# A change to a kernel

A Trainium2 kernel in raw Bass. Each change is traced through the code before it is run; then its result is given, and at the end why.

## The inputs

From the reference program:

~~~python
D_MODEL = 1024
BATCH = 1
SEQ = 1024
DEPTH = 1
D_MIX = D_MODEL
D_CONV = D_MIX // 2
CONV_GROUPS = 8
D_GLA = D_MIX - D_CONV
GLA_HEADS = 4
HEAD_V = D_GLA // GLA_HEADS
HEAD_K = HEAD_V // 2
D_GLA_K = GLA_HEADS * HEAD_K
GATE_RANK = 16
GATE_NORMALIZER = 16.0
CHUNK = 64
D_FF = 2816
CONV_WIDTH = 3
EPS = 1e-6
SPLIT_SIZES = (D_CONV, D_CONV, D_CONV,
               D_GLA_K, D_GLA_K, D_GLA, D_GLA,
               GATE_RANK, GATE_RANK)
D_IN = sum(SPLIT_SIZES)
N_MIXERS = 2
RMS_EPS = 1e-6
MLA_HEADS = 8
QK_NOPE_DIM = 128
QK_ROPE_DIM = 64
V_HEAD_DIM = 128
Q_LORA_RANK = 384
KV_LORA_RANK = 256
ROPE_THETA = 10000.0
Q_BLOCK = 128
MLA_WIDTH = MLA_HEADS * V_HEAD_DIM
MLA_QK_DIM = QK_NOPE_DIM + QK_ROPE_DIM
MLA_IN_WIDTH = Q_LORA_RANK + KV_LORA_RANK + QK_ROPE_DIM + MLA_WIDTH
HYENA_WIDTH = D_MODEL
HYENA_ORDER = 2
SHORT_CONV = 3
POS_EMB_DIM = 33
POS_BANDS = (POS_EMB_DIM - 1) // 2
FILTER_HIDDEN = 64
N_DIRS = 2
DECAY_TARGET = 1e-2
FAST_DECAY_PCT = 0.3
def setup_inputs(seed=0):
    out = dict(first_inputs(seed))
    for name, value in second_inputs(seed + 1).items():
        if name != "x":
            out[name + "_2"] = value
    return out
def setup_inputs(seed=0):
    import zlib
    import numpy as np
    out = dict(_drawn_inputs(seed))
    spreads = {}
    factors = {'gate_bias_fwd': 4.613,
     'gate_bias_bwd': 4.299,
     'l0_norm_2': 8.0,
     'l0_q_norm_2': 8.0,
     'l0_kv_norm_2': 8.0,
     'final_norm_2': 5.9}
    for name, (base, spread) in spreads.items():
        noise = np.random.default_rng([zlib.crc32(name.encode()), seed]).standard_normal(out[name].shape)
        drawn = base * np.exp(spread * noise) if base else spread * noise
        out[name] = jnp.asarray(drawn.astype(out[name].dtype))
    for name, factor in factors.items():
        out[name] = (out[name] * factor).astype(out[name].dtype)
    return out
~~~

## The kernel

This version passes the check below. Parts that the changes do not touch are left out, as marked.

~~~python
from contextlib import ExitStack
import concourse.bass as bass
from concourse import mybir
ACT = mybir.ActivationFunctionType
ALU = mybir.AluOpType
AX = mybir.AxisListType
F32 = mybir.dt.float32
F32R = mybir.dt.float32r
U8 = mybir.dt.uint8
P = 128
T = 1024
HT = 512
D = 1024
KT = D // P
# ... lines 15 to 17 left out
HEADS = 4
CH = 64
NCH = T // CH
DMA = 16
EPS = 1e-6
MH = 8
ROPE = 64
QR, KVR = 384, 256
# ... lines 26 to 31 left out
U_OUT = 25
U_FF = 33
U_LOOP = U_FF + 4
# ... lines 35 to 41 left out
C_HN = C_CN + CT
C_BIAS = C_HN + 1
# ... lines 44 to 47 left out
def block_kernel(nc, xT, w_units, cols, w_gate, cos_t, sin_t, ident_t, mask_t, outT):
    ctx = ExitStack()
    with ctx:
        def sem(name):
            return ctx.enter_context(nc.semaphore(name))
        def sb(name, shape, dt=F32):
            return ctx.enter_context(nc.sbuf_tensor(name, shape, dt))
# ... lines 55 to 60 left out
        gates = nc.dram_tensor("gates", (MH, P, T), F32, kind="Internal").ap()
        heads = nc.dram_tensor("heads", (MH, P, T), F32, kind="Internal").ap()
# ... lines 63 to 69 stand in the diff
        wl = sb("wl", [P, RING, 8, P], F32R)
        rstd = sb("rstd", [P, T])
        root = sb("root", [P, T])
        sq = sb("sq", [P, 2, T])
        stat = sb("stat", [P, 4, 4])
# ... lines 75 to 78 left out
        qd, kd, vt, _s, scf, scb, ty, qk1 = over(
            ("qd", [P, T], F32), ("kd", [P, T], F32), ("vt", [P, T], F32), ("pad1", [P, T], F32),
            ("scf", [P, HT], F32), ("scb", [P, HT], F32), ("ty", [P, T], F32), ("qk1", [P, 2, T], F32))
        yo, = over(("yo", [P, KT, T], F32))
# ... lines 83 to 87 left out
        ybh, ybl, qk0, ko, kot, vv, spv1 = over(
# ... lines 89 to 98 left out
        _y, _z, spv0, sc0, dec = over(
# ... lines 100 to 104 left out
        kph, kpl, cost, sint, cl, cq, acc = over(
            ("kph", [P, T], F32R), ("kpl", [P, T], F32R), ("cost", [P, T], F32), ("sint", [P, T], F32),
            ("cl", [P, CT, T], F32R), ("cq", [P, CT, T], F32), ("acc", [P, T], F32))
        _a, _b, knh, knl, rope, qhi = over(
            ("pad6", [P, 4, T], F32), ("pad7", [P, CT, T], F32), ("knh", [P, 2, T], F32R),
            ("knl", [P, 2, T], F32R), ("rope", [P, 2, HT], F32), ("qhi", [P, HT], F32R))
# ... lines 111 to 116 stand in the diff
            return psum[:, 2 * n:2 * n + 2, :].rearrange("p a b -> p (a b)")
        def head_parts(k):
# ... lines 119 to 128 left out
        unit_done = sem("unit_done")
        col_in, const_in, x_in = sem("col_in"), sem("const_in"), [sem(f"x_in{k}") for k in range(KT)]
        ones_set, m01_set, pad_set = sem("ones_set"), sem("m01_set"), sem("pad_set")
        mask_set = sem("mask_set")
        h_hi, h_lo, sq_ready, sq_used = sem("h_hi"), sem("h_lo"), sem("sq_ready"), sem("sq_used")
        root_ready, rstd_ready, evac = sem("root_ready"), sem("rstd_ready"), sem("evac")
        go_silu, spilled = sem("go_silu"), [sem(f"spilled{j}") for j in range(3)]
        gate_done, gate_fn, la_ready, cum_ready = sem("gate_done"), sem("gate_fn"), sem("la_ready"), sem("cum_ready")
        prod_ready, conv_mid, conv_sum = sem("prod_ready"), sem("conv_mid"), sem("conv_sum")
        ya_hi, ya_lo = sem("ya_hi"), sem("ya_lo")
        q_in, k_in, v_in, g_in = sem("q_in"), sem("k_in"), sem("v_in"), sem("g_in")
        exp_q, exp_k, to_last, exp_last = sem("exp_q"), sem("exp_k"), sem("to_last"), sem("exp_last")
        qi_ready, ki_ready, to_first = sem("qi_ready"), sem("ki_ready"), sem("to_first")
        kout_ready = sem("kout_ready")
        kt_done, vt_done, kot_ready, vv_ready = sem("kt_done"), sem("vt_done"), sem("kot_ready"), sem("vv_ready")
        kv_done, state_step, sc_done, sc_masked = sem("kv_done"), sem("state_step"), sem("sc_done"), sem("sc_masked")
        sc_ready, o_done, osq_ready, osum_done = sem("sc_ready"), sem("o_done"), sem("osq_ready"), sem("osum_done")
        oroot, o_norm, yb_hi, yb_lo = sem("oroot"), sem("o_norm"), sem("yb_hi"), sem("yb_lo")
        acc_step, half_sum, half_root, half_rstd = sem("acc_step"), sem("half_sum"), sem("half_root"), sem("half_rstd")
        half_tile, norm_sum = sem("half_tile"), sem("norm_sum")
        xr_in, res_scaled, res_ready, res_out = [sem("xr_in0"), sem("xr_in1")], sem("res_scaled"), sem("res_ready"), sem("res_out")
        yo_zero, up_evac, tap_sum = sem("yo_zero"), sem("up_evac"), sem("tap_sum")
# ... lines 151 to 153 left out
        csq_ready, cacc_step, csum_done, c_root, c_rstd = sem("csq_ready"), sem("cacc_step"), sem("csum_done"), sem("c_root"), sem("c_rstd")
# ... lines 155 to 170 left out
        PIECES = (
            ((1, 0, "N1", 6), (2, 0, "R1", 7), (2, 1, "V0", 7), (3, 0, "V1", 6), (3, 1, "K0", 7), (4, 0, "V2", 6),
# ... lines 173 to 178 stand in the diff
            for j, (at, where, kind, bk) in enumerate(PIECES[par]):
                if (at, where) == (step, place) and not (last and par and kind in AHEAD):
                    before = max((k + 1 for k in range(j) if PIECES[par][k][3] == bk), default=bk - 7)
                    found.append((base + j, kind, bk, base + before))
            return found
        def first_banks(number):
# ... lines 185 to 189 left out
        def _(sync):
# ... lines 191 to 218 left out
            for h in range(1, HEADS):
                sync.wait_ge(o_norm, 3 * h)
# ... lines 221 to 225 left out
            for k in range(KT):
                sync.wait_ge(fin_half, k + 1)
                sync.dma_start(outT[k, :, 0:HT], y3[:, k, 0:HT]).then_inc(out_half, DMA)
            sync.wait_ge(out_half, KT * DMA)
# ... lines 230 to 236 stand in the diff
            pool.memset(chunks[0:CH, :, 0:1], 0.0).then_inc(m01_set, 1)
            pool.wait_ge(m01_set, 2)
            pool.memset(chunks[CH:P, :, CH - 1:CH], 0.0).then_inc(m01_set, 1)
            pool.wait_ge(m01_set, 3)
            def split(u, s, slot_, loaded, used):
                pool.wait_ge(w_loaded[s], loaded)
                if used is not None:
                    pool.wait_ge(unit_done, used)
                pool.tensor_tensor(wh[:, slot_], wstage[:, s], ones[:, :].unsqueeze(1).to_broadcast([P, 8, P]),
                                   ALU.mult).then_inc(w_high, 1)
# ... lines 247 to 261 left out
            for h in range(1, HEADS):
                c3 = cum[:, h, :].rearrange("p (n c) -> p n c", c=CH)
                ko3 = ko[:, :].rearrange("p (n c) -> p n c", c=CH)
                pool.wait_ge(cum_ready, 2 * h + 2)
                pool.wait_ge(kt_done, h)
                pool.wait_ge(*((w_split, U_OUT + RING) if h == 1 else (ki_ready, h)))
                for rows, last, signal in ((slice(0, CH), CH - 1, to_first), (slice(CH, P), 0, to_last)):
                    pool.tensor_tensor(ko3[rows], c3[rows, :, last:last + 1].to_broadcast([CH, NCH, CH]),
                                       c3[rows], ALU.subtract).then_inc(signal, 1)
                    pool.wait_ge(to_first, h)
                pool.wait_ge(k_in, 2 * DMA * (h + 1))
                pool.wait_ge(exp_last, h + 1)
                pool.tensor_tensor(ko[:, :], kd[:, :], ko[:, :], ALU.mult).then_inc(kout_ready, 1)
# ... lines 275 to 281 stand in the diff
            for u in range(U_OUT + RING, (U_OUT // 6 + 1) * 6):
                split_one(u)
            def add_tiles(n):
                for k in range(1, KT):
                    pool.wait_ge(sq_ready, n * KT + k + 1)
                    pool.tensor_tensor(root[:, :], root[:, :], sq[:, k % 2, :], ALU.add).then_inc(sq_used, 1)
# ... lines 288 to 303 left out
        def _(pe):
# ... lines 305 to 325 left out
            def sums(out, x, start=True, stop=True):
                for half in range(2):
                    t = slice(half * HT, half * HT + HT)
                    mm = pe.matmul(out[:, t], ones[:, :], x[:, t], start=start, stop=stop)
                return mm
# ... lines 331 to 382 left out
            def gla_scores(h, s):
                qi, ki = ((qk0, qk1)[h % 2][:, n, :] for n in range(2))
# ... lines 385 to 387 left out
                for n in range(4):
                    tok = slice((4 * s + n) * P, (4 * s + n + 1) * P)
                    for way in range(2):
                        rows = slice(CH * way, CH * way + CH)
                        mm = pe.matmul(bank(2 + way)[:, n * P:(n + 1) * P], ki[rows, tok], qi[rows, tok],
                                       start=True, stop=True)
                mm.then_inc(sc_done, 1)
            def gla_output(h):
# ... lines 396 to 402 stand in the diff
                    pe.matmul(slot(0)[:, tok], vv[:, h % 2, tok], sc[:, tok], start=n % 4 == 0, stop=False,
                              skip_group_check=True)
                    for c in (2 * n, 2 * n + 1):
                        tok = slice(c * CH, (c + 1) * CH)
                        mm = pe.matmul(slot(0)[:, tok], spv[:, c, :], qi[:, tok], start=False,
                                       stop=c % 8 == 7, skip_group_check=True)
# ... lines 409 to 415 stand in the diff
                pe.wait_ge(evac, m + 27)
                for k in ks:
                    x, xk = Y[k]
                    if m < 2 and k >= 4:
                        pe.wait_ge(yb_lo, k - 3)
                    mm = products(slot((m + 1) % 3), (U_OUT + m) % RING, k, x, xk, k == 0, k == KT - 1)
                if ks[-1] == KT - 1:
                    mm.then_inc(unit_done, 1)
            for h in range(2):
                gla_turn(h)
# ... lines 426 to 436 left out
            pe.wait_ge(ya_lo, 4)
            pe.wait_ge(sc_masked, 2 * HEADS)
            out_unit(0, range(4))
            gla_norm(HEADS - 2)
# ... lines 441 to 447 stand in the diff
                out_unit(m)
            pe.wait_ge(w_split, U_FF)
            pe.wait_ge(evac, 27 + KT - 1)
            for half in range(2):
                t = slice(half * HT, half * HT + HT)
                for k, (x, xk) in enumerate(Y):
# ... lines 454 to 482 left out
            def ff_group(i, d, first):
                base = i * 12 + (U_LOOP + 6 * d)
# ... lines 485 to 599 left out
            def head_pair(pair, first, last):
                for par in range(2):
                    for n in range(8):
# ... lines 603 to 612 left out
                        elif not (first and par == 0):
# ... lines 614 to 620 stand in the diff
            with pe.Fori(1, 3) as pair:
# ... lines 622 to 671 left out
        def _(act):
            act.dma_start(col[:, :], cols).then_inc(col_in, DMA)
# ... lines 674 to 678 left out
            def high_and_square(src, gain, n, k):
                act.activation(hh[:, k, :], src, ACT.Copy, scale=col[:, gain + k:gain + k + 1]).then_inc(h_hi, 1)
# ... lines 681 to 698 stand in the diff
                    if j == 2:
# ... lines 700 to 702 left out
            with act.Fori(0, 4) as i:
                spills(i)
            act.wait_ge(rstd_ready, 1)
            for g in range(HEADS):
                z = sq[:, g % 2, :]
                act.wait_ge(evac, 14 + g)
                if g:
                    act.wait_ge(la_ready, g)
                act.activation(root[:, :], z, ACT.Abs).then_inc(gate_fn, 1)
                act.wait_ge(gate_fn, 3 * g + 1)
                act.activation(root[:, :], root[:, :], ACT.Exp, scale=-1.0).then_inc(gate_fn, 1)
                act.wait_ge(gate_fn, 3 * g + 2)
                act.activation(root[:, :], root[:, :], ACT.Ln, bias=1.0).then_inc(gate_fn, 1)
            for s in spilled:
                act.wait_ge(s, 4 * DMA)
            for way in range(2):
                rows = slice(CH * way, CH * way + CH)
                act.dma_start(kd[rows, :], mix[6 * P:6 * P + CH, :]).then_inc(k_in, DMA)
# ... lines 721 to 732 stand in the diff
                    act.wait_ge(state_step, 30 * (h - 1))
                last = cum[:, h, :].rearrange("p (n c) -> p n c", c=CH)
                act.activation(dec[0:CH, h % 2, :], last[0:CH, :, CH - 1], ACT.Exp, scale=1 / 16)
                act.activation(dec[CH:P, h % 2, :], last[CH:P, :, 0], ACT.Exp, scale=1 / 16)
                act.wait_ge(to_last, h + 1)
                act.activation(ko[:, :], ko[:, :], ACT.Exp, scale=1 / 16).then_inc(exp_last, 1)
            def decay_k(h):
                act.wait_ge(*((sc_done, 2 * (h - 1)) if h >= 2 else (unit_done, U_OUT)))
                act.activation((qk0, qk1)[h % 2][:, 1, :], cum[:, h, :], ACT.Exp, scale=-1 / 16).then_inc(exp_k, 1)
            def decay_q(h):
                act.wait_ge(*((o_done, h - 1) if h >= 2 else (unit_done, U_OUT)))
                act.activation((qk0, qk1)[h % 2][:, 0, :], cum[:, h, :], ACT.Exp, scale=1 / 16).then_inc(exp_q, 1)
            def turned_kv(h):
# ... lines 746 to 748 left out
                act.activation(kot[:, :], slot(2), ACT.Copy).then_inc(kot_ready, 1)
                act.wait_ge(vt_done, h + 1)
                act.activation(vv[:, h % 2, :], slot(3), ACT.Copy).then_inc(vv_ready, 1)
            def output_high(h):
# ... lines 753 to 761 stand in the diff
            for h in range(HEADS):
                if h + 2 < HEADS:
# ... lines 764 to 766 left out
                if h >= 2:
# ... lines 768 to 777 stand in the diff
            output_high(HEADS - 1)
            for k in range(2):
                act.dma_start(xr[:, k, :], xT[k]).then_inc(xr_in[k], DMA)
            def out_tile(m, b):
                act.wait_ge(unit_done, m + (U_OUT + 1))
                act.activation(yo[:, m, :], slot((b + 1) % 3), ACT.Copy)
                if not isinstance(m, int) or m >= 2:
                    act.wait_ge(acc_step, m - 1)
                act.activation(sq[:, b % 2, :], slot((b + 1) % 3), ACT.Square).then_inc(evac, 1)
            act.wait_ge(yb_lo, HEADS)
            for m in range(KT - 1):
                out_tile(m, m)
            for half in range(2):
                t = slice(half * HT, half * HT + HT)
                act.wait_ge(*((unit_done, U_FF) if half else (half_done, 1)))
                act.activation(yo[:, KT - 1, t], bank(4 + half), ACT.Copy)
                if half == 0:
                    act.wait_ge(acc_step, KT - 2)
                act.activation(sq[:, 1, t], bank(4 + half), ACT.Square).then_inc(evac if half else half_tile, 1)
                half_roots(half, 6 + half, half + 1)
            def residual(n, gain, source, dest):
                for k in range(KT):
                    act.wait_ge(res_ready, (n - 1) * KT + k + 1)
                    act.dma_start(dest[k], yo[:, k, :]).then_inc(res_out, DMA)
                    if k + 2 < KT:
# ... lines 803 to 810 stand in the diff
                act.wait_ge(a_mul, p + 1)
                act.activation(ah[:, b, :], cc[:, 1, :], ACT.Copy).then_inc(a_hi, 1)
            ff_pair(0, 0)
            ff_pair(1, 1)
            def ff_group(i, d, first):
                for j in range(2):
                    if not first:
                        act.wait_ge(unit_done, i * 12 + (U_LOOP + 6 * d - 6 + 0))
# ... lines 819 to 842 left out
            act.activation(kph[:, :], root[:, :], ACT.Copy).then_inc(kp_hi, 1)
            for n in range(CT):
                act.wait_ge(evac, 39 + n)
                if n >= 2:
                    act.wait_ge(cacc_step, n - 1)
                act.activation(sq[:, n % 2, :], cq[:, n, :], ACT.Square).then_inc(csq_ready, 1)
            def gate_tile(m, r):
                act.wait_ge(evac, m + 44)
# ... lines 851 to 865 stand in the diff
                    g = int(kind[1])
                    act.wait_ge(qp_sum, pair * 4 + (2 * par + g + (3 if kind in AHEAD else 1)))
                    act.activation(qhi[:, :], rope[:, 0, :], ACT.Copy).then_inc(qp_hi, 1)
                    return
                act.wait_ge(piece_done, number + 1)
# ... lines 871 to 878 left out
            def normalise(pair, par, n):
                c = pair * 16 + (8 * par + n)
                act.wait_ge(s_inv, c + 1)
                act.activation(pp[:, n % 4, :], pp[:, n % 4, :], ACT.Copy,
                               scale=stat[:, n % 4, 3:4]).then_inc(p_ready, 1)
# ... lines 884 to 912 left out
            def head_pair(pair, first, last):
                for par in range(2):
                    before = (pair, 0) if par else (pair - 1, 1)
                    for n in range(8):
# ... lines 917 to 942 left out
                        if last and par and n >= 3:
                            if n == 3:
                                act.wait_ge(piece_done, 4 * PAIR)
# ... lines 946 to 953 stand in the diff
            head_pair(0, True, False)
            with act.Fori(1, 3) as pair:
# ... lines 956 to 971 left out
            for m in range(KT - 1):
# ... lines 973 to 976 left out
                act.activation(y3[:, m, :], y3[:, m, :], ACT.Copy,
                               scale=col[:, C_FIN + m:C_FIN + m + 1]).then_inc(y_scaled, 1)
            for half in range(2):
# ... lines 980 to 983 left out
                act.activation(y3[:, KT - 1, t], y3[:, KT - 1, t], ACT.Copy,
                               scale=col[:, C_FIN + KT - 1:C_FIN + KT]).then_inc(y_scaled, 1)
# ... lines 986 to 991 left out
        def _(dve):
# ... lines 993 to 1019 left out
            dve.wait_ge(unit_done, 1)
            scaled(lr[:, :], slot(0)[0:32, :], evac)
            dve.memset(prod[:, 0:1], 0.0)
            dve.memset(prod[:, T + 1:T + 2], 0.0).then_inc(pad_set, 1)
            def spills(i):
                for j in range(3):
                    dve.wait_ge(unit_done, i * 3 + (j + 2))
                    if not isinstance(i, int):
                        dve.wait_ge(spilled[j], i * DMA)
                    scaled(spill[:, j, :], slot((1 + j) % 3), evac)
# ... lines 1030 to 1041 stand in the diff
                dve.tensor_tensor_scan(cum[0:CH, g, :], m01[0:CH, :], z[0:CH, :], 0.0, ALU.mult,
                                       ALU.add).then_inc(cum_ready, 1)
# ... lines 1044 to 1050 stand in the diff
                dve.wait_ge(unit_done, j * 3 + (U_CONV + 2))
                scaled(prod[:, 1:T + 1], slot(0), evac)
                dve.wait_ge(evac, j * 3 + 19)
                dve.tensor_tensor(prod[:, 1:T + 1], prod[:, 1:T + 1], gc[:, :], ALU.mult).then_inc(prod_ready, 1)
                dve.wait_ge(prod_ready, j + 1)
                dve.wait_ge(conv_mid, j + 1)
                dve.scalar_tensor_tensor(conv[:, :], prod[:, 0:T], tap(0), conv[:, :], ALU.mult,
                                         ALU.add).then_inc(conv_sum, 1)
                dve.wait_ge(conv_sum, j * 3 + 1)
# ... lines 1060 to 1096 stand in the diff
                if h or s:
                    dve.wait_ge(sc_ready, 2 * h + s)
                dve.copy_predicated(scf[:, :], mask[:, 0, :], bank(2))
                dve.copy_predicated(scb[:, :], mask[:, 1, :], bank(3)).then_inc(sc_masked, 1)
                dve.wait_ge(sc_masked, 2 * h + s + 1)
                dve.tensor_tensor(sc[:, s * HT:(s + 1) * HT], scf[:, :], scb[:, :], ALU.add).then_inc(sc_ready, 1)
            def states(h):
                spv = (spv0, spv1)[h % 2]
# ... lines 1105 to 1107 left out
                for n in range(NCH - 1):
                    for way, rows, c, to in ((0, slice(0, CH), n, n + 1),
                                             (1, slice(CH, P), NCH - 1 - n, NCH - 2 - n)):
                        if n:
                            dve.wait_ge(state_step, 30 * h + 2 * (n - 1) + way + 1)
                        dve.scalar_tensor_tensor(spv[rows, to, :], spv[rows, c, :],
                                                 dec[rows, h % 2, c:c + 1], chunk_kv(c)[rows, :], ALU.mult,
                                                 ALU.add).then_inc(state_step, 1)
# ... lines 1116 to 1130 stand in the diff
            first_keys()
            head_scores(0)
            head_scores(1)
            for h in range(HEADS):
# ... lines 1135 to 1140 stand in the diff
                else:
                    dve.wait_ge(signal, count)
                    dve.tensor_tensor(out, out, src, ALU.add).then_inc(signal, 1)
            for m in range(KT - 1):
                dve.wait_ge(evac, 30 + m)
                add_squares(root[:, :], sq[:, m % 2, :], m, acc_step, m)
# ... lines 1147 to 1152 left out
            def residual(n, post, gain):
                for k in range(KT + 1):
                    if k < KT:
# ... lines 1156 to 1160 left out
                        dve.tensor_tensor(yo[:, k, :], yo[:, k, :], xr[:, k % 2, :],
                                          ALU.add).then_inc(res_ready, 1)
                    if k:
                        low_of(yo[:, k - 1, :], gain, n, k - 1)
            dve.wait_ge(half_rstd, 2)
            residual(1, C_POST, C_FPRE)
            inverse(2)
# ... lines 1168 to 1181 stand in the diff
                        between(0)
                    for n in (0, 2):
                        dve.wait_ge(tap_sum, p * 6 + (3 * s + n // 2 + 1))
                        dve.scalar_tensor_tensor(cc[:, s, :], uu[:, s, n:n + T], tap(s, n), cc[:, s, :], ALU.mult,
                                                 ALU.add).then_inc(tap_sum, 1)
                between(1)
                dve.wait_ge(tap_sum, p * 6 + 6)
                dve.wait_ge(act_silu, p + 1)
                dve.tensor_tensor(cc[:, 1, :], cc[:, 1, :], cc[:, 0, :], ALU.mult).then_inc(a_mul, 1)
                between(2)
# ... lines 1192 to 1199 stand in the diff
                else:
                    dve.wait_ge(unit_done, base + 2)
                dve.tensor_tensor(yo[:, m, :], yo[:, m, :], slot(2 + m % 2), ALU.add).then_inc(down_evac, 1)
            def ff_group(i, d):
                base = i * 12 + (U_LOOP + 6 * d)
# ... lines 1205 to 1262 left out
            def gate_tile(m):
                dve.wait_ge(unit_done, U_L0 + 7 + m)
                if m >= 3:
                    dve.wait_ge(gate_out[m % 3], DMA * (m // 3))
                scaled(gspill[:, m % 3, :], slot(L0_SLOTS[6 + m]), evac)
# ... lines 1268 to 1270 left out
            for n in range(2):
                dve.wait_ge(c_root, n + 1)
                inv = (acc, root)[n][:, :]
# ... lines 1274 to 1287 left out
            def piece(number, kind, bk, out_before, pair, par):
                half = int(kind[1])
                if kind[0] == "R":
# ... lines 1291 to 1297 left out
                    dve.scalar_tensor_tensor(qps[:, half, :], f32(qhi[:, :]), col[:, C_LOW:C_LOW + 1],
                                             rope[:, 0, :], ALU.mult, ALU.add).then_inc(qp_lo, 1)
                    return
                if kind[0] == "K":
                    part = slice(half * HT, half * HT + HT)
                    out, high = knl[:, 1 - par, part], knh[:, 1 - par, part]
                elif kind[0] == "N":
                    out, high = qnl[:, half, :], qnh[:, half, :]
                else:
                    out, high = (x[:, 2 * half:2 * half + 2, :].rearrange("p a b -> p (a b)") for x in (vl, vh))
# ... lines 1308 to 1314 stand in the diff
            def maxima(pair, par, n):
                c = pair * 16 + (8 * par + n)
# ... lines 1317 to 1319 left out
                dve.tensor_scalar(stat[:, n % 4, 1:2], stat[:, n % 4, 0:1], -SOFT, None,
                                  ALU.mult).then_inc(s_bias, 1)
# ... lines 1322 to 1335 left out
            def head_pair(pair, first, last):
                for par in range(2):
                    before = (pair, 0) if par else (pair - 1, 1)
                    for n in range(8):
# ... lines 1340 to 1348 left out
                        elif not (first and par == 0):
# ... lines 1350 to 1352 left out
                        inverse_sum(pair, par, n)
                        if last and par and n >= 3:
# ... lines 1355 to 1361 stand in the diff
                head_pair(pair, False, False)
            head_pair(3, False, True)
# ... lines 1364 to 1454 left out
def _tables(np):
    inv = (1.0 / (np.float32(10000.0) ** (np.arange(0, ROPE, 2, dtype=np.float32) / np.float32(ROPE)))).astype(np.float32)
# ... lines 1457 to 1485 left out
~~~

## The check

Each version is built for the chip and then run in the instruction-level simulator with its race detector on. The run must end, and the outputs must be finite and agree with the reference within bounds. A version can fail by a data race, a semaphore race, a deadlock, NaN or inf, wrong values, a read of memory that it has not written, or a refusal by the build. The simulator fills memory that was never written with NaN and refuses most reads of bytes that still belong to an earlier tile. The race detector takes semaphore waits and drains, with what follows from them, as order. Queue order serves between TensorE's matmuls and transposes, except in the row-tile case below; on another engine it does not order a compute instruction's write after an earlier compute instruction's read, whatever the distance. It also counts as data races, when nothing orders them, two engines on one PSUM bank and 32-partition quadrant, reads included; two matmuls from different row tiles of one tiling mode into one bank and quadrant; and two Pool instructions in which different Q7 cores both read or both write the same 16 partitions, the cores being counted from each operand's start partition. A wait on an engine's compute instruction covers its earlier compute instructions. Most reads of SBUF or PSUM bytes last written under another tensor's name are refused, padding included.

## Change 1, to the kernel above

~~~diff
--- before.py
+++ after.py
@@ -63,7 +63,7 @@
         col = sb("col", [P, NC])
         idn = sb("idn", [P, P])
         ones = sb("ones", [P, P])
-        epsc = sb("epsc", [P, 1])
+        epsc = sb("epsc", [P, 2])
         mask = sb("mask", [P, 2, HT], U8)
         wstage = sb("wstage", [P, STG, 8, P])
         wh = sb("wh", [P, RING, 8, P], F32R)
@@ -111,6 +111,7 @@
         sb("region3", [P, 15 * T + 8])
         psum = ctx.enter_context(nc.psum_tensor("psum", [P, 8, HT], F32))
         tys = (ty, rstd)
+        roots = (root, root, root, kot)
         def bank(n):
             return psum[:, n, :]
         def slot(n):
@@ -173,6 +174,7 @@
              (4, 1, "K1", 7), (5, 0, "V3", 6), (5, 1, "N0", 7), (6, 0, "R0", 7)),
             ((1, 0, "N1", 6), (2, 0, "R1", 7), (3, 0, "K0", 6), (4, 0, "K1", 7), (5, 0, "N0", 6), (6, 0, "R0", 7)))
         AHEAD = ("K0", "K1", "N0", "R0")
+        FIRST = ("K0", "R0", "K1", "N0")
         PAIR = len(PIECES[0]) + len(PIECES[1])
         def pieces(pair, par, step, place, last):
             base, found = pair * PAIR + (len(AHEAD) + len(PIECES[0]) * par), []
@@ -230,7 +232,8 @@
         @block.gpsimd
         def _(pool):
             pool.memset(ones[:, :], 1.0)
-            pool.memset(epsc[:, :], EPS).then_inc(ones_set, 1)
+            pool.memset(epsc[:, 1:2], EPS * CH)
+            pool.memset(epsc[:, 0:1], EPS).then_inc(ones_set, 1)
             pool.memset(m01[:, :], 1.0).then_inc(m01_set, 1)
             pool.wait_ge(m01_set, 1)
             chunks = m01[:, :].rearrange("p (n c) -> p n c", c=CH)
@@ -275,7 +278,10 @@
                 ki = (qk0, qk1)[h % 2][:, 1, :]
                 pool.wait_ge(exp_k, h + 1)
                 pool.tensor_tensor(ki, kd[:, :], ki, ALU.mult).then_inc(ki_ready, 1)
-            for h in range(HEADS):
+            pool.wait_ge(q_in, 2 * DMA * HEADS)
+            pool.wait_ge(exp_q, HEADS)
+            pool.tensor_tensor(qk1[:, 0, :], qd[:, :], qk1[:, 0, :], ALU.mult).then_inc(qi_ready, 1)
+            for h in range(HEADS - 1):
                 pool.wait_ge(yb_hi, h + 1)
                 pool.tensor_tensor(ybl[:, h, :], tys[h % 2][:, :], ybh[:, h, :].bitcast(F32),
                                    ALU.subtract).then_inc(yb_lo, 1)
@@ -396,7 +402,9 @@
                 qi, sc, spv = (qk0, qk1)[h % 2][:, 0, :], (sc0, sq[:, 1, :])[h % 2], (spv0, spv1)[h % 2]
                 pe.wait_ge(sc_ready, 2 * h + 2)
                 pe.wait_ge(state_step, 30 * (h + 1))
-                if h:
+                if h == HEADS - 1:
+                    pe.wait_ge(osq_ready, h)
+                elif h:
                     pe.wait_ge(oroot, h)
                 for n in range(TT):
                     tok = slice(n * P, (n + 1) * P)
@@ -409,7 +417,9 @@
                 mm.then_inc(o_done, 1)
             def gla_norm(h):
                 pe.wait_ge(osq_ready, h + 1)
-                sums(slot(0), sq[:, 0, :]).then_inc(osum_done, 1)
+                if h == HEADS - 2:
+                    pe.wait_ge(state_step, 30 * HEADS)
+                sums(slot(3 if h == HEADS - 2 else 0), sq[:, 0, :]).then_inc(osum_done, 1)
             Y = [((yah, yal), k) for k in range(4)] + [((ybh, ybl), k) for k in range(4)]
             def out_unit(m, ks=range(KT)):
                 pe.wait_ge(w_split, m + (U_OUT + 1))
@@ -441,7 +451,7 @@
             gla_output(HEADS - 1)
             out_unit(1, range(4))
             gla_norm(HEADS - 1)
-            for ks in (range(4, KT - 1), [KT - 1]):
+            for ks in ([4, 5], [6], [7]):
                 for m in range(2):
                     out_unit(m, ks)
             for m in range(2, KT - 1):
@@ -614,7 +624,7 @@
                             turn(*before, n + 6)
                         for todo_piece in pieces(pair, par, n, 1, last):
                             piece(*todo_piece, pair, par)
-            for number, kind in enumerate(AHEAD):
+            for number, kind in enumerate(FIRST):
                 piece(number, kind, *first_banks(number), -1, 1)
             pe.wait_ge(evac, 51)
             head_pair(0, True, False)
@@ -681,18 +691,18 @@
                 if k >= 3:
                     act.wait_ge(sq_used, n * (KT - 1) + k - 2)
                 act.activation(sq[:, k % 2, :] if k else root[:, :], src, ACT.Square).then_inc(sq_ready, 1)
-            def take_root(out, src, count, done, signal):
-                act.activation(out, src, ACT.Sqrt, bias=epsc[:, :], scale=1.0 / count).then_inc(signal, 1)
+            def take_root(out, src, count, eps, signal):
+                act.activation(out, src, ACT.Sqrt, bias=epsc[:, eps:eps + 1], scale=1.0 / count).then_inc(signal, 1)
             def half_roots(half, n, count):
                 act.wait_ge(half_sum, count)
-                take_root(root[:, half * HT:half * HT + HT], bank(n), D, None, half_root)
+                take_root(root[:, half * HT:half * HT + HT], bank(n), D, 0, half_root)
             act.wait_ge(col_in, DMA)
             for k in range(KT):
                 act.wait_ge(x_in[k], DMA)
                 high_and_square(xin[:, k, :], C_PRE, 0, k)
             act.wait_ge(norm_sum, 1)
             act.wait_ge(ones_set, 1)
-            take_root(root[:, :], slot(3), D, None, root_ready)
+            take_root(root[:, :], slot(3), D, 0, root_ready)
             def spills(i):
                 for j in range(3):
                     act.wait_ge(evac, i * 3 + (j + 2))
@@ -721,12 +731,17 @@
                 act.dma_start(qd[rows, :], mix[0:CH, :]).then_inc(q_in, DMA)
             act.dma_start(vt[:, :], mix[P:2 * P, :]).then_inc(v_in, DMA)
             act.dma_start(sgo[:, :], mix[2 * P:3 * P, :]).then_inc(g_in, DMA)
-            with act.Fori(0, 4) as j:
+            def centre_tap(j):
                 act.wait_ge(prod_ready, j + 1)
                 act.activation(conv[:, :], prod[:, 1:T + 1], ACT.Copy,
                                scale=col[:, bass.ds(j * 3 + (C_CA + 1), 1)]).then_inc(conv_mid, 1)
+            def conv_high(j):
                 act.wait_ge(conv_sum, j * 3 + 3)
                 act.activation(yah[:, j, :], conv[:, :], ACT.Copy).then_inc(ya_hi, 1)
+            with act.Fori(0, 3) as j:
+                centre_tap(j)
+                conv_high(j)
+            centre_tap(3)
             def decay_last(h):
                 act.wait_ge(cum_ready, 2 * h + 2)
                 if h >= 2:
@@ -753,9 +768,13 @@
                 act.wait_ge(o_norm, 3 * h + 3)
                 act.activation(ybh[:, h, :], tys[h % 2][:, :], ACT.Copy).then_inc(yb_hi, 1)
             for h in range(2):
+                if h:
+                    act.wait_ge(ya_lo, 4)
                 decay_last(h)
                 decay_k(h)
                 decay_q(h)
+                if h == 0:
+                    conv_high(3)
                 turned_kv(h)
             decay_last(2)
             decay_k(2)
@@ -768,10 +787,12 @@
                     act.wait_ge(yb_lo, h - 1)
                 act.activation(tys[h % 2][:, :], slot(0), ACT.Copy)
                 act.activation(sq[:, 0, :], slot(0), ACT.Square).then_inc(osq_ready, 1)
+                act.wait_ge(osum_done, h + 1)
+                if 0 < h < HEADS - 1:
+                    act.wait_ge(o_norm, 3 * h - 1)
+                take_root(roots[h][:, :], slot(3 if h == HEADS - 2 else 0), P, 1, oroot)
                 if h:
                     output_high(h - 1)
-                act.wait_ge(osum_done, h + 1)
-                take_root(root[:, :], slot(0), P, None, oroot)
                 if h + 3 < HEADS:
                     decay_last(h + 3)
                     decay_k(h + 3)
@@ -803,8 +824,14 @@
                         act.dma_start(xr[:, k % 2, :], source[k + 2]).then_inc(xr_in[k % 2], DMA)
                     high_and_square(yo[:, k, :], gain, n, k)
                 act.wait_ge(norm_sum, n + 1)
-                take_root(root[:, :], slot(3), D, None, root_ready)
+                take_root(root[:, :], slot(3), D, 0, root_ready)
             residual(1, C_FPRE, xT, resid1)
+            act.wait_ge(h_lo, 2 * KT)
+            act.wait_ge(res_out, KT * DMA)
+            for k in range(KT):
+                act.activation(yo[:, k, :].rearrange("p (a b) -> p a b", b=P),
+                               ones[:, :].unsqueeze(1).to_broadcast([P, KT, P]), ACT.Copy,
+                               scale=0.0).then_inc(yo_zero, 1)
             def ff_pair(p, b):
                 act.wait_ge(tap_sum, p * 6 + 3)
                 act.activation(cc[:, 0, :], cc[:, 0, :], ACT.Silu).then_inc(act_silu, 1)
@@ -851,15 +878,19 @@
                 act.activation(gspill[:, r, :], gspill[:, r, :], ACT.Silu).then_inc(gate_silu, 1)
                 act.wait_ge(gate_silu, m + 1)
                 act.dma_start(gates[m], gspill[:, r, :]).then_inc(gate_out[r], DMA)
+            gate_tile(0, 0)
+            gate_tile(1, 1)
             for n in range(2):
                 act.wait_ge(csum_done, n + 1)
-                take_root((acc, root)[n][:, :], slot(3), (QR, KVR)[n], None, c_root)
+                take_root((acc, root)[n][:, :], slot(3), (QR, KVR)[n], 0, c_root)
                 for k in (range(QT), range(QT, CT))[n]:
                     act.wait_ge(c_norm, k + 1)
                     if k == 0:
                         act.wait_ge(res_out, 2 * KT * DMA)
                     act.activation(ch[:, k, :], cq[:, k, :], ACT.Copy).then_inc(c_hi, 1)
-            for m in range(KT):
+                if n == 0:
+                    gate_tile(2, 2)
+            for m in range(3, KT):
                 gate_tile(m, m % 3)
             def piece(number, kind, bk, out_before, pair, par):
                 if kind[0] == "R":
@@ -946,8 +977,8 @@
                             if n >= 4:
                                 load_head(n - 2)
                             head_high(n - 3)
-            for number, kind in enumerate(AHEAD):
-                if kind == "N0":
+            for number, kind in enumerate(FIRST):
+                if kind == "R0":
                     for j, gate_stored in enumerate(gate_out):
                         act.wait_ge(gate_stored, (3, 3, 2)[j] * DMA)
                 piece(number, kind, *first_banks(number), -1, 1)
@@ -1030,12 +1061,19 @@
             spills(0)
             with dve.Fori(1, 4) as i:
                 spills(i)
+            def biased(g):
+                dve.wait_ge(gate_done, g + 1)
+                if g >= 2:
+                    dve.wait_ge(cum_ready, 2 * g - 2)
+                dve.tensor_scalar(sq[:, g % 2, :], slot((13 + g) % 3), col[:, C_BIAS + g:C_BIAS + g + 1], None,
+                                  ALU.add).then_inc(evac, 1)
             dve.wait_ge(m01_set, 3)
             for g in range(HEADS):
                 z = sq[:, g % 2, :]
-                dve.wait_ge(gate_done, g + 1)
-                dve.tensor_scalar(z, slot((13 + g) % 3), col[:, C_BIAS + g:C_BIAS + g + 1], None,
-                                  ALU.add).then_inc(evac, 1)
+                if g == 0:
+                    biased(0)
+                if g + 1 < HEADS:
+                    biased(g + 1)
                 dve.wait_ge(gate_fn, 3 * g + 3)
                 dve.scalar_tensor_tensor(z, z, 0.0, root[:, :], ALU.min, ALU.subtract).then_inc(la_ready, 1)
                 dve.wait_ge(la_ready, g + 1)
@@ -1044,7 +1082,7 @@
                 dve.tensor_tensor_scan(cum[CH:P, g, ::-1], m01[CH:P, ::-1], z[CH:P, ::-1], 0.0, ALU.mult,
                                        ALU.add).then_inc(cum_ready, 1)
             dve.wait_ge(pad_set, 1)
-            with dve.Fori(0, 4) as j:
+            def convolved(j):
                 tap = lambda n: col[:, bass.ds(j * 3 + (C_CA + n), 1)]
                 dve.wait_ge(unit_done, j * 3 + (U_CONV + 1))
                 scaled(gc[:, :], slot(2), evac)
@@ -1060,37 +1098,48 @@
                 dve.scalar_tensor_tensor(conv[:, :], prod[:, 2:T + 2], tap(2), conv[:, :], ALU.mult,
                                          ALU.add).then_inc(conv_sum, 1)
                 dve.wait_ge(unit_done, j * 3 + (U_CONV + 3))
+            def gated_conv(j):
                 scaled(gb[:, :], slot(1), evac)
                 dve.wait_ge(evac, j * 3 + 20)
                 dve.wait_ge(conv_sum, j * 3 + 2)
                 dve.tensor_tensor(conv[:, :], conv[:, :], gb[:, :], ALU.mult).then_inc(conv_sum, 1)
+            def conv_low(j):
                 dve.wait_ge(ya_hi, j + 1)
                 dve.tensor_tensor(yal[:, j, :], conv[:, :], f32(yah[:, j, :]), ALU.subtract).then_inc(ya_lo, 1)
-            dve.memset(scf[:, :], 0.0)
-            dve.memset(scb[:, :], 0.0)
-            dve.wait_ge(unit_done, U_OUT)
-            for spv in (spv0, spv1):
-                dve.memset(spv[0:CH, 0, :], 0.0)
-                ins = dve.memset(spv[CH:P, NCH - 1, :], 0.0)
-            ins.then_inc(pad_set, 1)
-            dve.wait_ge(pad_set, 2)
+            with dve.Fori(0, 3) as j:
+                convolved(j)
+                gated_conv(j)
+                conv_low(j)
+            convolved(3)
             def queries(h):
                 qi = (qk0, qk1)[h % 2][:, 0, :]
                 dve.wait_ge(q_in, 2 * DMA * (h + 1))
                 dve.wait_ge(exp_q, h + 1)
-                dve.scalar_tensor_tensor(qi, qd[:, :], CH ** -0.5, qi, ALU.mult, ALU.mult).then_inc(qi_ready, 1)
+                dve.tensor_tensor(qi, qd[:, :], qi, ALU.mult).then_inc(qi_ready, 1)
             def first_keys():
                 c3 = cum[:, 0, :].rearrange("p (n c) -> p n c", c=CH)
                 ko3 = ko[:, :].rearrange("p (n c) -> p n c", c=CH)
+                dve.wait_ge(unit_done, U_OUT)
                 for rows, last in ((slice(0, CH), CH - 1), (slice(CH, P), 0)):
                     ins = dve.tensor_tensor(ko3[rows], c3[rows, :, last:last + 1].to_broadcast([CH, NCH, CH]),
                                             c3[rows], ALU.subtract)
                 ins.then_inc(to_last, 1)
+                gated_conv(3)
                 dve.wait_ge(k_in, 2 * DMA)
                 dve.wait_ge(exp_last, 1)
                 dve.tensor_tensor(ko[:, :], kd[:, :], ko[:, :], ALU.mult).then_inc(kout_ready, 1)
                 dve.wait_ge(exp_k, 1)
                 dve.tensor_tensor(qk0[:, 1, :], kd[:, :], qk0[:, 1, :], ALU.mult).then_inc(ki_ready, 1)
+                queries(0)
+                conv_low(3)
+                dve.wait_ge(ya_lo, 4)
+                dve.memset(scf[:, :], 0.0)
+                dve.memset(scb[:, :], 0.0)
+                for spv in (spv0, spv1):
+                    dve.memset(spv[0:CH, 0, :], 0.0)
+                    ins = dve.memset(spv[CH:P, NCH - 1, :], 0.0)
+                ins.then_inc(pad_set, 1)
+                dve.wait_ge(pad_set, 2)
             def masked(h, s):
                 sc = (sc0, sq[:, 1, :])[h % 2]
                 dve.wait_ge(sc_done, 2 * h + s + 1)
@@ -1116,15 +1165,17 @@
             def head_norm(h):
                 out = tys[h % 2][:, :]
                 dve.wait_ge(oroot, h + 1)
-                dve.reciprocal(root[:, :], root[:, :]).then_inc(o_norm, 1)
+                inv = roots[h][:, :]
+                dve.reciprocal(inv, inv).then_inc(o_norm, 1)
                 dve.wait_ge(o_norm, 3 * h + 1)
-                dve.tensor_tensor(out, out, root[:, :], ALU.mult).then_inc(o_norm, 1)
+                dve.tensor_tensor(out, out, inv, ALU.mult).then_inc(o_norm, 1)
                 dve.wait_ge(o_norm, 3 * h + 2)
                 dve.wait_ge(g_in, DMA * (h + 1))
                 dve.scalar_tensor_tensor(out, out, col[:, C_HN:C_HN + 1], sgo[:, :], ALU.mult,
                                          ALU.mult).then_inc(o_norm, 1)
             def head_scores(h):
-                queries(h)
+                if 0 < h < HEADS - 1:
+                    queries(h)
                 masked(h, 0)
                 states(h)
                 masked(h, 1)
@@ -1135,6 +1186,9 @@
                 if h + 2 < HEADS:
                     head_scores(h + 2)
                 head_norm(h)
+            dve.wait_ge(yb_hi, HEADS)
+            dve.tensor_tensor(ybl[:, HEADS - 1, :], tys[(HEADS - 1) % 2][:, :], f32(ybh[:, HEADS - 1, :]),
+                              ALU.subtract).then_inc(yb_lo, 1)
             def add_squares(out, src, m, signal, count):
                 if m == 0:
                     dve.tensor_copy(out, src).then_inc(signal, 1)
@@ -1168,14 +1222,14 @@
             dve.memset(uu[:, :, 0:1], 0.0)
             dve.memset(uu[:, :, T + 1:T + 2], 0.0).then_inc(pad_set, 1)
             dve.wait_ge(pad_set, 3)
-            dve.wait_ge(res_out, KT * DMA)
-            dve.memset(yo[:, :, :], 0.0).then_inc(yo_zero, 1)
-            dve.wait_ge(yo_zero, 1)
-            def ff_pair(p, b, base, between, first=0):
+            def ff_pair(p, b, base, between, first=0, together=False):
                 tap = lambda s, n: col[:, bass.ds(p * 6 + (C_CF + 3 * s + n), 1)]
-                for s in range(2):
+                def projected(s):
                     dve.wait_ge(unit_done, base + (s + 1))
                     scaled(uu[:, s, 1:T + 1], slot(first + s), up_evac)
+                for s in range(2):
+                    for now in ((0, 1) if s == 0 else ()) if together else (s,):
+                        projected(now)
                     dve.wait_ge(up_evac, p * 2 + (s + 1))
                     dve.tensor_scalar(cc[:, s, :], uu[:, s, 1:T + 1], tap(s, 1), None, ALU.mult).then_inc(tap_sum, 1)
                     if s:
@@ -1192,8 +1246,9 @@
                 dve.wait_ge(a_hi, p + 1)
                 dve.tensor_tensor(al[:, b, :], cc[:, 1, :], f32(ah[:, b, :]), ALU.subtract).then_inc(a_lo, 1)
             nothing = lambda m: None
-            ff_pair(0, 0, U_FF, nothing)
+            ff_pair(0, 0, U_FF, nothing, 0, True)
             ff_pair(1, 1, U_FF + 2, nothing, 2)
+            dve.wait_ge(yo_zero, KT)
             def down(base, groups, m):
                 if m < KT - 1:
                     dve.wait_ge(down_done, groups * 7 + (m + 1))
@@ -1308,7 +1363,7 @@
                 low(out, bank(bk), high, plain(number, pair, par, kind), piece_hi, piece_out)
             def plain(number, pair, par, kind):
                 if isinstance(pair, int) and pair < 0:
-                    return number + 1
+                    return {"K0": 1, "K1": 2, "N0": 3}[kind]
                 order = [p[2] for p in PIECES[par]]
                 here = sum(k[0] != "R" for k in order[:order.index(kind) + 1])
                 return pair * 12 + (3 + 8 * par + here)
@@ -1355,7 +1410,7 @@
                             head_low(n - 3)
             def head_low(k):
                 low(head_parts(k)[1], sq[:, k % 2, :], head_parts(k)[0], k + 1, oh_ready, ol_ready)
-            for number, kind in enumerate(AHEAD):
+            for number, kind in enumerate(FIRST):
                 piece(number, kind, *first_banks(number), -1, 1)
             head_pair(0, True, False)
             with dve.Fori(1, 3) as pair:
~~~

### Trace

1. Hunks in order.
- `epsc` becomes [P, 2].
- `roots = (root, root, root, kot)` is added.
- `FIRST` is added.
- Pool fills `epsc[:, 1:2]` with EPS * CH.
- Pool gains the head 3 query product (`qk1`, `qi_ready`) and drops the head 3 `ybl` subtract (`yb_lo`).
- PE `gla_output(3)` waits `osq_ready`. `gla_norm(2)` sums into slot 3 after `state_step` 120. `out_unit` pieces become [4, 5], [6], [7].
- PE, ACT and DVE use `FIRST`.
- ACT `take_root` takes an eps column. The fourth conv trip is peeled. `take_root` precedes `output_high`. ACT zeroes `yo`. Gate tiles 0 to 2 come earlier, and the gate-store wait moves to R0.
- DVE hoists `biased(g + 1)`, peels conv trip 3 into `first_keys`, drops `CH ** -0.5`, does `ybl[3]`, evacuates both of ff pair 0 first, and waits `yo_zero` KT.

2. Scale: does dropping 1/8 from the queries change the result? The head output grows by 8 and its square by 64. The root uses EPS * 64, so the ratio is unchanged. Column 1 is written before column 0, whose increment of `ones_set` covers it. Values agree.

3. `biased`: for g = 2 (called in trip 1) it waits `gate_done` 3 and `cum_ready` 2, which both scans of g = 0 have raised. It writes `sq[:, 0]`, whose ACT reader (Abs of g = 0) is covered by the `gate_fn` 3 wait of trip 0. For g = 3 it waits `cum_ready` 4, the scans of g = 1. `root` stays guarded by ACT's `la_ready` g. The count `evac` 14 to 17 keeps its order.

4. Peeled conv: is there a cycle?
- DVE: `convolved(3)` needs `conv_mid` 4, from ACT `centre_tap(3)`. Then come `to_last` 1 and `gated_conv(3)`, raising `conv_sum` to 12. DVE then waits `exp_last` 1, `exp_k` 1, `exp_q` 1 and `ya_hi` 4.
- ACT: `decay_last(0)` needs `to_last` 1, then `decay_k(0)`, `decay_q(0)`, and `conv_high(3)` needs `conv_sum` 12.

Every wait points backwards, so no cycle. `gated_conv(3)` reads slot 1, which is banks 2 and 3 where `gla_scores(0)` writes. Its waits, lines 385 to 387, are left out; a wait on head 0's `qi_ready` would cover the read, since `queries(0)` follows it on DVE.

5. `decay_last(0)` writes `dec` after only `cum_ready` 2 and, by queue, after ACT's `prod_ready` 4 wait. It formerly followed `conv_sum` 12. Whether `dec` shares bytes with something the last conv unit or `gb` uses depends on the layouts in left-out lines 83 to 104. This stays open and unweighted.

6. Roots: `take_root(1)` writes `root` after `o_norm` 2, which is `head_norm(0)`'s multiply. `take_root(2)` waits `o_norm` 5, the multiply of head 1. `take_root(3)` writes `kot`, whose last PE reads precede `osum_done` 4. DVE then reads `kot` under that name. The `o_norm` increments all come from DVE.

7. Slot 3: `gla_norm(2)` writes banks 6 and 7 after all DVE chunk reads (`state_step` 120). `states(3)` runs in DVE trip h = 1, before `head_norm(1)`. ACT trip 0 reaches `decay_q(3)` after `take_root(0)`, which lets `gla_output(1)` pass its `oroot` 1. `gla_output(3)` needs slot 0 read by ACT for head 2, and `osq_ready` 3 follows both the Copy and the Square. No block is seen.

8. Query on Pool: `qi_ready` now has DVE raising 1 to 3 and Pool raising the fourth. Pool waits `q_in` 128. `qd` is one buffer, so the head 3 load must follow DVE's head 2 read; the line that enforces this is in left-out 191 to 218. With that, Pool's increment comes last.

9. `yb_lo`: the same question for the other moved instruction. Pool runs `for h in range(HEADS - 1)`: wait `yb_hi` h + 1, then `.then_inc(yb_lo, 1)`, for heads 0, 1, 2. DVE runs `dve.wait_ge(yb_hi, HEADS)` and then writes `ybl[:, 3, :]` with `.then_inc(yb_lo, 1)`.

Does anything order Pool's third increment before DVE's one? `yb_hi` 4 comes from `output_high(3)`, which waits `o_norm` 12 only. ACT trip h = 3 waits `yb_lo` 2 before writing `tys[1]`; nothing printed asks for 3. `output_high(2)` raises `yb_hi` to 3 after `take_root(3)`, so DVE may already be in `head_norm(3)` as Pool starts `ybl[2]`. That norm waits `oroot` 4, its own `o_norm` counts and `g_in` 64. The `g_in` load waits `o_norm` 9, which is DVE's own count. None of these includes Pool's `ybl[2]`.

10. Who waits on the ambiguous value? `out_unit(m, [6])` for m = 0 and 1 does `pe.wait_ge(yb_lo, k - 3)` = 3 and then multiplies with `ybl` head 2 (`Y[6]`).
- Value 3 can be Pool 0, Pool 1, Pool 2, the intended set.
- Value 3 can also be Pool 0, Pool 1, DVE 3, while Pool still writes `ybl[:, 2, :]`.

Timing leaves it near too: the Trainium skill's GPSIMD engine reference has a two-input add at N = 2048 costing 4497 ns on Pool against 2293 ns on VectorE, so at T = 1024 Pool's subtract is roughly half its figure. DVE's path is three norm operations, an ACT copy and a subtract, part of which may overlap `output_high(2)`. Order is not established by duration in any case. Previously all four increments came from Pool in sequence, so count 3 had one meaning. The wait for 4 before k = 7 is sound, as is ACT's `yb_lo` HEADS, but both follow or sit beside the ambiguous wait.

11. Remaining places.
- `yo` zeroing: ACT waits `h_lo` 16 (DVE low parts done and, through them, the high copies), has waited `norm_sum` for the squares, and waits `res_out` 128 for the stores. Eight increments match `yo_zero` KT. It reads `ones`, finite, times 0.
- `ff_pair(0, ..., True)`: evacuates slots 0 and 1 after U_FF + 1 and U_FF + 2. `up_evac` 1 and 2 keep their meaning.
- Early gate tiles: ACT waits `evac` 44 to 46 before `csum_done`. DVE's placing of them lies in left-out 1268 to 1270 and 1274 to 1287.
- `FIRST`: all three engines take the same order. `plain` gives K0 1, K1 2, N0 3, matching the non-R order. ACT's stored-gate wait precedes R0, which uses `rope` and `qhi`.

12. Weighing. The eps and scale change, root reuse, slot 3 and zeroing hold on the printed lines. The fault is the split producer of `yb_lo`: the wait for 3 can be met by either Pool's head 2 or DVE's head 3 increment, with no ordering between them. The unordered PE read of `ybl` head 2 is its consequence in data terms, but the semaphore itself is what the detector should name first. The aliasing of `dec` is a lesser, unseen risk. The forecast is a semaphore race.

Verdict before the run: it fails with a semaphore race (chance of passing: 10 in 100).

### Result

The version failed with a semaphore race.

~~~text
SemaphoreRace: DVE (I-8470) increments semaphore 166:yb_lo from 3 to 4 and is not ordered after PE (I-1559)'s wait for it >= 3, which can be met by Pool (I-325) (incremented it to 3) and also by this update: on hardware the wait may pass after either.
~~~

## Trying a fix

Steps 9 and 10 found this: DVE I-8470 is the `ybl` head 3 subtract, Pool I-325 the head 2 one, and PE I-1559 the wait for 3 before k = 6. DVE must count Pool's third `yb_lo` before adding the fourth.

~~~diff
--- before.py
+++ after.py
@@ -1188,4 +1188,5 @@
                 head_norm(h)
             dve.wait_ge(yb_hi, HEADS)
+            dve.wait_ge(yb_lo, HEADS - 1)
             dve.tensor_tensor(ybl[:, HEADS - 1, :], tys[(HEADS - 1) % 2][:, :], f32(ybh[:, HEADS - 1, :]),
                               ALU.subtract).then_inc(yb_lo, 1)
~~~

DVE's increment now follows all three increments from Pool, so the waits for 1, 2 and 3 have one meaning each, and 4 means all heads. No cycle arises: Pool's third subtract needs `yb_hi` 3, which ACT raises without any wait on this DVE subtract. The remaining risk is a fault that the first one hid: the mixed producers of `qi_ready`, whose order likely rests on the left-out `qd` load, the earlier `dec` write, or the early gate tiles. Chance of passing: 80 in 100.

The patched version passed the check.

The pass confirms that the added wait removes the reported race; the patched version was not run on a chip. It cures the fault, since all of Pool's increments now precede DVE's. It gives up any overlap of DVE's head 3 subtract with Pool's head 2 one. "DVE must count Pool's third" is too strong: a semaphore of its own for head 3 would serve too. The forecast's `qd` load rests on left-out lines.

## Why change 1 failed

An increment that a wait did not count, but that could meet it in place of a counted one, is safe only when ordered after that wait or after the increments it counted; the rule is the checker's, for waits for at least a count. The starting kernel had Pool make all four increments in sequence. On a chip the result could be wrong: the Trainium skill's architecture page says engines run in parallel, synchronized only by semaphores, so PE may multiply unfinished `ybl` head 2 data.

The trace in hindsight. The forecast of the trace was right. Step 9 decided it, by asking whether anything orders Pool's third increment before DVE's; step 10 tied that to PE's wait for 3, the semaphore and count in the message.

These counts of the trace hold when recounted: `g_in` 64, `o_norm` 9 and 12, `yb_lo` 2 for ACT's trip 3, `conv_sum` 12, `q_in` 128, and `plain` 1, 2, 3. Two steps are false, both beside the fault. Step 7 puts `decay_q(3)` after `take_root(0)` in ACT's trip 0, but the lines that follow that root in the trip are printed and call only `decay_last(3)` and `decay_k(3)`. Step 11 puts ACT's waits for `evac` 44 to 46 before `csum_done`, but `gate_tile(2, 2)`, which waits for 46, comes after the wait for `csum_done` 1 and before the wait for 2. Neither changes the verdict.

Step 4 (bank 2 and 3 reads), step 5 (`dec`), step 8 (`qd` reload) and step 11 (early gate tiles) left points to left-out lines. The patched version keeps all of these and passed, which settles those doubts for the checker only.

To carry over. When one trip of a loop moves to another engine but keeps the loop's semaphore, check each wait for an intermediate count: if the wait is not meant to count the moved increment, and that increment is ordered neither after the wait nor after the increments that the wait is meant to count, the count no longer names one set of finished work.
